# A change to a kernel

A Trainium2 kernel in raw Bass. Each change is traced through the code before it is run; then its result is given, and at the end why.

## The inputs

From the reference program:

~~~python
D_MODEL = 1024
BATCH = 1
SEQ = 512
DEPTH = 1
D_FF = 2816
D_PLE = 256
D_GMLP = D_MODEL
N_SGU_GROUPS = 4
CHUNK = 128
D_POOL = D_MODEL
POOL_WINDOWS = (2, 4, 8, 16)
N_POOL_GROUPS = len(POOL_WINDOWS)
D_IN = 2 * D_GMLP + D_POOL + 2 * D_MODEL
EPS = 1e-6
PLE_DIM = 256
D_MIX = D_MODEL
HEAD_DIM = 64
RMS_EPS = 1e-6
CONV_W = D_MIX // 4
CONV_K = 3
NSA_HEADS = 6
NSA_KV_HEADS = 2
NSA_GROUP = NSA_HEADS // NSA_KV_HEADS
NSA_W = NSA_HEADS * HEAD_DIM
NSA_KV_W = NSA_KV_HEADS * HEAD_DIM
CMP_BLOCK = 32
CMP_STRIDE = 16
SLC_BLOCK = 64
SLC_TOPK = 16
WIN = 512
Q_BLOCK = 128
FORCE_SCORE = 1e4
DIL_PAIRS = ((128, 1), (512, 4), (2048, 16))
DIL_HEADS_PER_PAIR = 2
DIL_HEADS = DIL_HEADS_PER_PAIR * len(DIL_PAIRS)
DIL_W = DIL_HEADS * HEAD_DIM
DIL_BLOCK = 128
IN_SIZES = ((CONV_W,) * 4
            + (NSA_W,) + (NSA_KV_W,) * 6
            + (NSA_HEADS * 3, NSA_W)
            + (DIL_W,) * 4)
D_IN_2 = sum(IN_SIZES)
_drawn_inputs = setup_inputs
def setup_inputs(seed=0):
    out = dict(first_inputs(seed))
    for name, value in second_inputs(seed + 1).items():
        if name != "x":
            out[name + "_2"] = value
    return out
def setup_inputs(seed=0):
    import zlib
    import numpy as np
    out = dict(_drawn_inputs(seed))
    spreads = {}
    factors = {'ffn1_pre_g': 4.346,
     'ffn1_post_g': 6.114,
     'mix_pre_g': 3.965,
     'sgu_norm_g': 23.774,
     'sgu_b': 8.0,
     'pool_scale': 6.094,
     'mix_post_g': 4.649,
     'ffn2_pre_g': 7.28,
     'ffn2_post_g': 8.0,
     'ple_pre_g': 8.0,
     'ple_post_g': 5.193,
     'norm_mix_2': 3.697,
     'conv_b_2': 34.098,
     'cmp_pe_2': 3.257,
     'p_2': 4.297,
     'w_ple_gate_2': 6.116,
     'w_ple_proj_2': 4.275}
    for name, (base, spread) in spreads.items():
        noise = np.random.default_rng([zlib.crc32(name.encode()), seed]).standard_normal(out[name].shape)
        drawn = base * np.exp(spread * noise) if base else spread * noise
        out[name] = __import__('jax').numpy.asarray(drawn.astype(out[name].dtype))
    for name, factor in factors.items():
        out[name] = (out[name] * factor).astype(out[name].dtype)
    return out
~~~

## The kernel

This version passes the check below. Parts that the changes do not touch are left out, as marked.

~~~python
from contextlib import ExitStack
import concourse.bass as bass
from concourse import mybir
F32 = mybir.dt.float32
F32R = mybir.dt.float32r
BF16 = mybir.dt.bfloat16
ALU = mybir.AluOpType
ACT = mybir.ActivationFunctionType
AX = mybir.AxisListType.X
T = 512
D = 1024
FF = 2816
KD = D // 128
NEG = -1.0e30
EPS = 1e-6
NRAW = 3
NSPLIT = 3
AHEAD = 2
COLS = [("ffn1_pre_g", 8), ("ffn1_post_g", 8), ("mix_pre_g", 8), ("sgu_norm_g", 8), ("pool_scale", 8),
        ("mix_post_g", 8), ("ffn2_pre_g", 8), ("ffn2_post_g", 8), ("ple_pre_g", 8), ("ple_post_g", 8),
        ("norm_mix_2", 8), ("norm_final_2", 8), ("conv_w_2", 6), ("conv_b_2", 2)]
class Queue:
    def __init__(self, sem):
        self.sem, self.count, self.items, self.met = sem, 0, [], {}
    def put(self, make, *after, inc=True):
        waits = []
        for tok in flat(after):
            key = tok[0].name
            if self.met.get(key, 0) < tok[1]:
                self.met[key] = tok[1]
                waits.append(tok)
        self.items.append((waits, make, self.sem if inc else None))
        if inc:
            self.count += 1
            return (self.sem, self.count)
        return None
    def run(self, eng):
        for waits, make, sem in self.items:
            for s, v in waits:
                eng.wait_ge(s, v)
            ins = make(eng)
            if sem is not None:
                ins.then_inc(sem, 1)
def flat(toks):
    for t in toks:
        if t is None:
            continue
        if isinstance(t, list):
            yield from flat(t)
        else:
            yield t
def now(*toks):
    last = {}
    for s, v in flat(toks):
        if s.name not in last or last[s.name][1] < v:
            last[s.name] = (s, v)
    return list(last.values())
class Ring:
    def __init__(self, aps):
        self.aps, self.free, self.at = aps, [[] for _ in aps], 0
    def take(self):
        i = self.at % len(self.aps)
        self.at += 1
        return i, self.aps[i], self.free[i]
class Operand:
    def __init__(self, hi, lo, first=0):
        self.hi, self.lo, self.first = hi, lo, first
        n = hi.shape[1]
        self.ready = [[] for _ in range(n)]
        self.early = [[] for _ in range(n)]
        self.war = [[] for _ in range(n)]
def two_blocks(nc, a, out):
    ctx = ExitStack()
    with ctx:
        def sem(name):
            return ctx.enter_context(nc.semaphore(name))
        base, top = 16512, 229344
        place = {"at": base}
        def at(name, shape, dt, offset):
            return nc.alloc_sbuf_tensor_at(name, shape, dt, offset=offset)
        def sb(name, shape, dt):
            n = 1
            for s in shape[1:]:
                n *= s
            n *= 2 if dt == BF16 else 4
            o = place["at"]
            place["at"] = o + (n + 31) // 32 * 32
            assert place["at"] <= top, (name, place["at"] - top)
            return at(name, shape, dt, o), o
# ... lines 90 to 96 left out
        f, f_o = sb("f", [128, KD, T], F32)
        raw, _ = sb("raw", [128, NRAW, 1024], F32)
        whi, _ = sb("whi", [128, NSPLIT, 1024], F32R)
        wlo, _ = sb("wlo", [128, NSPLIT, 1024], F32R)
# ... lines 101 to 158 left out
        G = [ctx.enter_context(nc.psum_tensor(f"G{i}", [128, T], F32)) for i in range(4)]
        X = [ctx.enter_context(nc.psum_tensor(f"X{i}", [128, T], F32)) for i in range(4)]
        gfree = [[] for _ in range(4)]
        xfree = [[] for _ in range(4)]
        pe, dve, sca, pool, sp = (Queue(sem(n)) for n in ("s_pe", "s_dve", "s_act", "s_pool", "s_sp"))
        raw_sem = [sem(f"s_raw{i}") for i in range(NRAW)]
        s_out = sem("s_out")
        n_sem = [0]
        def load(q, dst, src, *after):
            n_sem[0] += 1
            s = sem(f"s_ld{n_sem[0]}")
            q.put(lambda e: e.dma_start(dst, src).then_inc(s, 16), *after, inc=False)
            return (s, 16)
        def mm(o, lhs, rhs, start, stop, *after, inc=False):
            return pe.put(lambda e: e.matmul(o, lhs, rhs, start=start, stop=stop), *after, inc=inc)
        def tr(o, i, idn, *after, inc=False):
            return pe.put(lambda e: e.transpose(o, i, idn), *after, inc=inc)
        def act(o, i, fn, *after, **kw):
            return sca.put(lambda e: e.activation(o, i, fn, **kw), *after)
        def copy(q, o, i, *after):
            if q is sca:
                return act(o, i, ACT.Copy, *after)
            return q.put(lambda e: e.tensor_copy(o, i), *after)
        def tt(q, o, i0, i1, op, *after):
            return q.put(lambda e: e.tensor_tensor(o, i0, i1, op), *after)
        def stt(o, i0, s, i1, op0, op1, *after):
            return dve.put(lambda e: e.scalar_tensor_tensor(o, i0, s, i1, op0, op1), *after)
        def ts(q, o, i, s1, s2, op0, op1, *after):
            if s2 is None:
                return q.put(lambda e: e.tensor_scalar(o, i, s1, None, op0), *after)
            return q.put(lambda e: e.tensor_scalar(o, i, s1, s2, op0, op1), *after)
        def red(o, i, op, *after, **kw):
            return dve.put(lambda e: e.tensor_reduce(o, i, AX, op, **kw), *after)
        def rec(o, i, *after):
            return dve.put(lambda e: e.reciprocal(o, i), *after)
# ... lines 194 to 196 left out
        units = []
        split_done, pe_done = [], []
        sent = [0]
        raw_count = [0] * NRAW
        raw_tok = []
        def add_units(pieces_of, nk, wid):
            first = len(units)
            for k0 in range(0, nk, 2):
                units.append((pieces_of(k0, min(2, nk - k0)), min(2, nk - k0), wid))
            return (first, nk, wid)
        def plain(w, parts, row0=0):
            def pieces(k0, n):
                o, got = 0, []
                for c0, c1 in parts:
                    src = w[row0 + k0 * 128:row0 + (k0 + n) * 128, c0:c1].rearrange("(k p) c -> p k c", p=128)
                    got.append((0, 128, 0, n, o, c1 - c0, src))
                    o += c1 - c0
                return got
            return pieces
        def send(j):
            pieces, nk, wid = units[j]
            s = j % NRAW
            after = split_done[j - NRAW] if j >= NRAW else []
            v = raw[:, s, 0:nk * wid].rearrange("p (k c) -> p k c", k=nk)
            for p0, p1, k0, n, o, c, src in pieces:
                dst = v[p0:p1, k0:k0 + n, o:o + c] if o is not None else c(v[p0:p1, k0])
                sp.put(lambda e, dst=dst, src=src: e.dma_start(dst, src).then_inc(raw_sem[s], 16), after, inc=False)
                raw_count[s] += 16
            raw_tok.append((raw_sem[s], raw_count[s]))
        def split(j):
            pieces, nk, wid = units[j]
            n = nk * wid
            r, d = j % NRAW, j % NSPLIT
            used = pe_done[j - NSPLIT] if j >= NSPLIT else None
            hi = act(whi[:, d, 0:n], raw[:, r, 0:n], ACT.Copy, raw_tok[j], used)
            split_done.append([hi])
            lows.append((j, wlo[:, d, 0:n], raw[:, r, 0:n], whi[:, d, 0:n].bitcast(F32), [hi, raw_tok[j], used]))
        lows = []
        def low_parts():
            while lows:
                j, o, w, hi, after = lows.pop(0)
                split_done[j].append(tt(dve, o, w, hi, ALU.subtract, after))
        reach = [0]
        def ahead(n):
            low_parts()
            while len(split_done) <= min(n + reach[0], len(units) - 1):
                while sent[0] <= min(len(split_done) + NRAW - 1, len(units) - 1):
                    low_parts()
                    send(sent[0])
                    sent[0] += 1
                split(len(split_done))
        background = []
        def pump():
            while background:
                try:
                    next(background[0])
                    return
                except StopIteration:
                    background.pop(0)
        def drain_background():
            while background:
                pump()
        def gemm(group, x, tiles, by_token=False, order=None, pumps=(), hooks=None, ks=None):
            first, nk, wid = group
            done = [None] * tiles
            order = order or list(range(tiles))
            for u in range(0, nk, 2):
                n = first + u // 2
                ahead(n)
                if lows and lows[0][0] <= n:
                    low_parts()
                d = n % NSPLIT
                kn = min(2, nk - u)
                tok = None
                for ti, m in enumerate(order):
                    for kk in range(kn):
                        k = ks[u + kk] if ks else u + kk
                        wv = [w[:, d, kk * wid:(kk + 1) * wid] for w in (whi, wlo)]
                        xv = [v[:, x.first + k, :] for v in (x.hi, x.lo)]
                        for wi, xi in ((0, 0), (1, 0), (0, 1)):
                            if by_token:
                                o, lhs, rhs = G[m][:, 0:wid], xv[xi][:, m * 128:(m + 1) * 128], wv[wi]
                            else:
                                lhs = wv[wi][:, m * 128:(m + 1) * 128]
                                o, rhs = G[m][:, :], xv[xi]
                            s, e = u + kk == 0 and wi + xi == 0, u + kk == nk - 1 and xi == 1
                            inc = (kk == kn - 1 and xi == 1) and (u + kk == nk - 1 or ti == tiles - 1)
                            tok = mm(o, lhs, rhs, s, e, split_done[n], (x.ready if xi else x.early)[x.first + k],
                                     gfree[m] if s else None, inc=inc)
                            if e:
                                done[m] = tok
                    low_parts()
                    if ti in pumps:
                        pump()
                    if hooks and (u, ti) in hooks:
                        hooks[u, ti]()
                pe_done.append(tok)
            for k in range(nk):
                x.war[x.first + k] = [pe_done[-1]]
            return done
        at_bank = [0]
        def gemm_tile(n):
            b = at_bank[0] % 2
            at_bank[0] += 1
            ahead(n)
            d = n % NSPLIT
            for k in range(KD):
                for wi, xi in ((0, 0), (1, 0), (0, 1)):
                    w, x = (whi, wlo)[wi][:, d, k * 128:(k + 1) * 128], (XO.hi, XO.lo)[xi][:, k, :]
                    s, e = k == 0 and wi + xi == 0, k == KD - 1 and xi == 1
                    t = mm(G[b][:, :], w, x, s, e, split_done[n], (XO.ready if xi else XO.early)[k], gfree[b] if s else None, inc=e)
                if k % 2:
                    pump()
                if k == 3:
                    low_parts()
            pe_done.append(t)
            for k in range(KD):
                XO.war[k] = [t]
            return b, t
        def split_tile(i, t, tok, x, k):
            hi = act(x.hi[:, k, :], t, ACT.Copy, tok, x.war[k])
            lo = tt(dve, x.lo[:, k, :], t, x.hi[:, k, :].bitcast(F32), ALU.subtract, hi, x.war[k])
            x.early[k], x.ready[k] = [hi], [hi, lo]
            if i is not None:
                tmps.free[i] = [lo]
        XO, AO, BO = Operand(xh, xl), Operand(ah, al), Operand(bh, bl)
        PO = Operand(bh, bl, 4)
        A = a
        plan = {}
        def ffn_units(name, wg, wu, wd):
            for hf, (g0, g1) in enumerate(((0, 6), (6, 11))):
                for g in range(g0, g1):
                    c = g * 256
                    def pieces(k0, n, c=c):
                        return [(0, 128, 0, n, o, 256,
                                 w[k0 * 128:(k0 + n) * 128, c:c + 256].rearrange("(k p) c -> p k c", p=128))
                                for o, w in ((0, wg), (256, wu))]
                    plan[name, "gu", g] = add_units(pieces, KD, 512)
                for c in range(2):
                    plan[name, "dn", hf, c] = add_units(plain(wd, [(c * 512, c * 512 + 512)], g0 * 256),
                                                        2 * (g1 - g0), 512)
        def two(name, w, nk, c0=0):
            for c in range(2):
                plan[name, c] = add_units(plain(w, [(c0 + c * 512, c0 + c * 512 + 512)]), nk, 512)
        def inter(names):
            for c in range(2):
                for name, w, nk, c0 in names:
                    plan[name, c] = add_units(plain(w, [(c0 + c * 512, c0 + c * 512 + 512)]), nk, 512)
        ffn_units("ffn1", A["ffn1_w_gate"][0], A["ffn1_w_up"][0], A["ffn1_w_down"][0])
        win = A["w_in"][0]
        two("v", win, KD, D)
        two("u", win, KD, 0)
        two("c", win, KD, 2 * D)
        inter([("ga", win, KD, 3 * D), ("oa", A["w_out_a"][0], KD, 0)])
        inter([("gb", win, KD, 4 * D), ("ob", A["w_out_b"][0], KD, 0)])
        two("wo", A["w_o"][0], KD)
        ffn_units("ffn2", A["ffn2_w_gate"][0], A["ffn2_w_up"][0], A["ffn2_w_down"][0])
        for name, c in (("pp", 0), ("pg", 0), ("pg", 1), ("pp", 1)):
            w, nk = (A["ple_w_proj"][0], 2) if name == "pp" else (A["ple_w_gate"][0], KD)
            plan[name, c] = add_units(plain(w, [(c * 512, c * 512 + 512)]), nk, 512)
        w2 = A["w_in_2"][0]
        for name, parts in (("dq", [(2578, 2962)]), ("dk", [(2962, 3346)]), ("dv", [(3346, 3730)]),
                            ("vg", [(1792, 1920), (2048, 2194)])):
            plan[name] = add_units(plain(w2, parts), KD, sum(c1 - c0 for c0, c1 in parts))
        def column(*parts):
            o, got = 0, []
            for c0, c1 in parts:
                got.append((0, 128, 0, KD, o, c1 - c0, w2[:, c0:c1].rearrange("(k p) c -> p k c", p=128)))
                o += c1 - c0
            units.append((got, KD, 128))
            return len(units) - 1
        def pair_column(c0, r_):
            return column(*[(c0 + 192 * g + 64 * r_, c0 + 192 * g + 64 * r_ + 64) for g in range(2)])
        tiles_in = [(("q", r_), pair_column(1024, r_)) for r_ in range(3)]
        tiles_in += [(("kv", n), column((c, c + 128))) for n, c in enumerate((1408, 1536, 1664, 1920))]
        tiles_in += [(("nz", r_), pair_column(2194, r_)) for r_ in range(3)]
        tiles_in += [((n, m), column((c + 128 * m, c + 128 * m + 128))) for n, c in (("b", 0), ("c", 256))
                     for m in range(2)]
        tiles_in += [((n, m), column((c + 128 * m, c + 128 * m + 128))) for m in range(2)
                     for n, c in (("h", 512), ("z", 768))]
        tiles_in += [(("dz", m), column((3730 + 128 * m, 3858 + 128 * m))) for m in range(3)]
        wout2 = A["w_out_2"][0]
        out2_k = [0, 1, 2, 3, 5, 6, 7, 4]
        def wout_pieces(c0):
            def rows(p0, p1, k, r0):
                return (p0, p1, k, 1, 0, 512, wout2[r0:r0 + p1 - p0, c0:c0 + 512].rearrange("p (k c) -> p k c", k=1))
            def pieces(k0, n):
                got = []
                for i, k in enumerate(out2_k[k0:k0 + n]):
                    if 2 <= k < 5:
                        got += [rows(64 * g, 64 * g + 64, i, 256 + 192 * g + 64 * (k - 2)) for g in range(2)]
                    else:
                        got.append(rows(0, 128, i, k * 128))
                return got
            return pieces
        for c in range(2):
            plan["out2", c] = add_units(wout_pieces(c * 512), KD, 512)
        inter([("pg2", A["w_ple_gate_2"][0], KD, 0), ("pp2", A["w_ple_proj_2"][0], 2, 0)])
        xrow = f[:, :, :].rearrange("p k t -> p (k t)").rearrange("p (i c) -> p i c", i=4)
        grow = tmp_t[0:8, 3, 0:128]
        g_tok = load(sp, grow, A["ffn1_pre_g"][0].rearrange("(a c) -> a c", c=128))
        x_tok = []
        for n in range(4):
            x_tok.append(load(sp, xrow[:, :, n * 256:(n + 1) * 256],
                              A["x"][0].rearrange("(i p) c -> p i c", p=128)[:, :, n * 256:(n + 1) * 256]))
            if n < 3:
                send(n)
                sent[0] += 1
        colat, r = {}, 0
        for name, n in COLS:
            colat[name] = r
            r += n
        def col(name, m):
            return cols[:, colat[name] + m:colat[name] + m + 1]
        k1 = pool.put(lambda e: e.memset(ident[:, :], 0.0))
        k_id = pool.put(lambda e: e.affine_select(out=ident[:, :], in_=ident[:, :], compare_op=ALU.not_equal, fill=1.0,
                                                  base=0, pattern=[[-1, 128]], channel_multiplier=1), k1)
        k_ones = pool.put(lambda e: e.memset(ones[:, :], 1.0))
        k_eps = pool.put(lambda e: e.memset(eps[:, :], EPS))
        k_g = tr(X[2][:, 0:8], grow, ident[0:8, 0:8], g_tok, k_id, inc=True)
        k_cols = copy(dve, cols[:, 0:8], X[2][:, 0:8], k_g)
        xfree[2] = [k_cols]
        tmps.free[3] = [k_g]
        def lo(k):
            XO.ready[k] = [stt(XO.lo[:, k, :], h[:, k, :], col("ffn1_pre_g", k), XO.hi[:, k, :].bitcast(F32), ALU.mult,
                               ALU.subtract, XO.early[k])]
        h_tok = [None] * KD
        f_tok = [None] * KD
        def turn(k):
            b = k % 2
            for i in range(4):
                t = tr(X[b][:, i * 128:(i + 1) * 128], xrow[:, i, k * 128:(k + 1) * 128], ident[:, :],
                       x_tok[k // 2], k_id, xfree[b], inc=(i == 3))
            h_tok[k] = copy(dve, h[:, k, :], X[b][:, :], t)
            xfree[b] = [h_tok[k]]
            XO.early[k] = [act(XO.hi[:, k, :], h[:, k, :], ACT.Copy, h_tok[k], k_cols, scale=col("ffn1_pre_g", k))]
            f_tok[:] = [[t] for _ in range(KD)]
        for k in range(4):
            turn(k)
            if k:
                lo(k - 1)
            if k == 1:
                split(0)
            if k == 2:
                low_parts()
        lo(3)
        hs = [h[:, m, :] for m in range(KD)]
        fs = [f[:, m, :] for m in range(KD)]
        def sqrt_soon():
            act(lnr[:, 0:1], eps[:, 0:1], ACT.Sqrt, k_eps)
        class Sums:
            def __init__(self):
                self.first, self.acc, self.k_acc = True, None, None
            def gather(self, tile, tok):
                if self.acc is None:
                    self.ai, self.acc, fr = acts.take()
                    self.k_acc = act(self.acc, tile, ACT.Square, tok, fr)
                    return
                i, s, fr = sqs.take()
                k = act(s, tile, ACT.Square, tok, fr)
                self.k_acc = tt(pool, self.acc, self.acc, s, ALU.add, k, self.k_acc)
                sqs.free[i] = [self.k_acc]
            def gathered(self, last=False):
                acts.free[self.ai] = [self.total(self.acc, self.k_acc, last)]
            def add(self, tile, tok, last=False, ring=sqs):
                i, s, fr = ring.take()
                ring.free[i] = [self.total(s, act(s, tile, ACT.Square, tok, fr), last)]
            def total(self, s, k, last):
                for i in range(4):
                    self.t = mm(X[0][:, i:i + 1], s[:, i * 128:(i + 1) * 128], ones[:, 0:1], self.first and i == 0,
                                last and i == 3, k, k_ones, xfree[0] if self.first else None, inc=(i == 3))
                self.first = False
                return self.t
            def factor(self):
                k = act(rtok[:, :], X[0][:, 0:4], ACT.Sqrt, self.t, k_eps, rtok_free[0], bias=eps[:, 0:1],
                        scale=1.0 / D)
                xfree[0] = [k]
                self.rt = rec(rtok[:, :], rtok[:, :], k)
                rtok_free[0] = [self.rt]
            def diagonal(self):
                self.si, self.s, fr = sqs.take()
                self.dg = []
                for i in range(4):
                    o, r = self.s[:, i * 128:(i + 1) * 128], rtok[:, i:i + 1]
                    if i % 2:
                        self.dg.append(act(o, ident[:, :], ACT.Copy, self.rt, fr, scale=r))
                    else:
                        self.dg.append(ts(dve, o, ident[:, :], r, None, ALU.mult, None, self.rt, fr))
                rtok_free[0] = now(self.dg)
            def spread(self):
                for i in range(4):
                    t = mm(X[1][:, i * 128:(i + 1) * 128], ones[:, :], self.s[:, i * 128:(i + 1) * 128], True, True,
                           self.dg[i], xfree[1], inc=(i == 3))
                sqs.free[self.si] = [t]
                return t
        rtok_free = [None]
        class Stats(Sums):
            def tile(self, m):
                self.gather(hs[m], h_tok[m])
            def hooks(self):
                def last():
                    self.gathered(True)
                    self.factor()
                    self.diagonal()
                def end():
                    t = self.spread()
                    self.k = copy(dve, rpre[:, :], X[1][:, :], t)
                    xfree[1] = [self.k]
                return {(6, 0): last, (6, 2): end}
        def operand_hi(m, gain, tok):
            XO.early[m] = [act(XO.hi[:, m, :], hs[m], ACT.Copy, tok, k_cols, XO.war[m], scale=gain)]
        def operand_lo(m, gain):
            k = stt(XO.lo[:, m, :], hs[m], gain, XO.hi[:, m, :].bitcast(F32), ALU.mult, ALU.subtract, XO.early[m],
                    XO.war[m])
            XO.ready[m] = [k]
        class First(Stats):
            def pair(self, k):
                turn(k)
                split(len(split_done))
                turn(k + 1)
                lo(k)
                low_parts()
                lo(k + 1)
            def all(self):
                self.pair(6)
                reach[0] = AHEAD
                for m in range(KD):
                    self.tile(m)
            def hooks(self):
                return {(0, 0): lambda: self.pair(4), (2, 1): self.all, **Stats.hooks(self)}
        class Post(Sums):
            def __init__(self):
                Sums.__init__(self)
                self.toks = [None] * KD
                self.between = lambda: None
                self.k = None
            def tile(self, j, tok):
                self.toks[j] = tok
                if j < 4:
                    self.gather(fs[j], tok)
                else:
                    self.add(fs[j], tok, j == KD - 1, sqs if j < 6 else acts)
            def hooks(self):
                return {(6, 0): self.gathered}
            def factors(self):
                self.factor()
                self.diagonal()
            def along(self):
                self.k = self.spread()
            def end(self, gain, then):
                if self.k is None:
                    self.factors()
                    self.along()
                k = self.k
                st = Stats()
                for m in range(KD):
                    s = stt(fs[m], fs[m], gain(m), X[1][:, :], ALU.mult, ALU.mult, k, self.toks[m], k_half)
                    h_tok[m] = tt(dve, hs[m], hs[m], fs[m], ALU.add, s, h_tok[m])
                    f_tok[m] = [h_tok[m]]
                    operand_hi(m, col(then, m), h_tok[m])
                    st.tile(m)
                    if m == 0:
                        self.between()
                    if m:
                        operand_lo(m - 1, col(then, m - 1))
                    if m == 4:
                        ahead(len(split_done) - AHEAD)
                    if m == 5:
                        low_parts()
                operand_lo(KD - 1, col(then, KD - 1))
                xfree[1] = [s]
                return st
        def ffn(name, st, post_n, then, pumps=(), fill=None):
            hid = lambda i: (AO, i) if i < 8 else (BO, i - 8)
            toks = [None] * KD
            post = Post()
            for hf, (g0, g1) in enumerate(((0, 6), (6, 11))):
                for g in range(g0, g1):
                    done = gemm(plan[name, "gu", g], XO, 4, order=[0, 2, 1, 3], hooks=st.hooks() if g == 0 else None,
                                pumps=pumps if g else ())
                    made = []
                    for p in range(2):
                        si, s, fr = acts.take()
                        k = tt(dve, s, G[p][:, :], rpre[:, :], ALU.mult, st.k, done[p], fr)
                        gfree[p] = [k]
                        k1 = act(s, s, ACT.Silu, k)
                        i, t, fr = tmps.take()
                        k = tt(dve, t, G[2 + p][:, :], rpre[:, :], ALU.mult, done[2 + p], fr)
                        gfree[2 + p] = [k]
                        k = tt(pool, t, t, s, ALU.mult, k1, k)
                        acts.free[si] = [k]
                        made.append((i, t, k))
                    for p, (i, t, k) in enumerate(made):
                        split_tile(i, t, k, *hid(2 * (g - g0) + p))
                nk = 2 * (g1 - g0)
                both = Both(AO, BO, nk)
                for c in range(2):
                    done = gemm(plan[name, "dn", hf, c], both, 4, hooks=post.hooks() if hf and c else None)
                    if hf and c:
                        sqrt_soon()
                    def take(m, hf=hf, c=c, done=done):
                        j = 4 * c + m
                        if hf == 0:
                            toks[j] = act(fs[j], G[m][:, :], ACT.Copy, done[m], f_tok[j])
                        else:
                            toks[j] = tt(dve, fs[j], G[m][:, :], fs[j], ALU.add, done[m], toks[j])
                        gfree[m] = [toks[j]]
                        if hf:
                            post.tile(j, toks[j])
                    if fill and hf and c:
                        fill(take, post)
                    else:
                        for m in range(4):
                            take(m)
                both.close()
            return post.end(lambda m: half[:, 8 * post_n + m:8 * post_n + m + 1], then)
        class Both:
            def __init__(self, p, q, n):
                self.p, self.q, self.n, self.first = p, q, n, 0
                self.early, self.ready = p.early + q.early, p.ready + q.ready
                self.war = [None] * 16
                self.hi, self.lo = Pair(p.hi, q.hi), Pair(p.lo, q.lo)
            def close(self):
                for k in range(self.n):
                    (self.p if k < 8 else self.q).war[k % 8] = self.war[k]
        class Pair:
            def __init__(self, p, q):
                self.p, self.q = p, q
            def __getitem__(self, at):
                return self.p[at] if at[1] < 8 else self.q[:, at[1] - 8, :]
        k_idb = k_inv = k_mc = k_mb = k_md = k_cm = k_half = k_wst = sgb_t = pw_t = None
        def prepare():
            nonlocal k_idb, k_inv, k_mc, k_mb, k_md, k_cm, k_half, k_wst, sgb_t, pw_t, k_cols
            ti, rows, fr = tmps.take()
            g_toks = []
            for name, n in COLS:
                src = A[name][0].rearrange("k (a c) -> (k a) c", c=128) if name == "conv_w_2" else \
                    (A[name] if name == "norm_final_2" else A[name][0]).rearrange("(a c) -> a c", c=128)
                g_toks.append(load(sp, rows[colat[name]:colat[name] + n, 0:128], src, fr))
            ws_t = load(pool, wsr[:, :, :], A["sgu_w"][0].rearrange("g t s -> t g s"))
            sgb_t = load(pool, sgub[:, :, :].rearrange("p g t -> p (g t)"),
                         A["sgu_b"].rearrange("a g t -> a (g t)").partition_broadcast(128))
            pw_t = load(pool, poolw[:, :, :, :], A["pool_w"][0].rearrange("g (k p) d -> p g k d", p=128))
            for g in range(4):
                k_ws = pool.put(lambda e, g=g: e.affine_select(out=wsr[:, g, :], in_=wsr[:, g, :], pattern=[[-1, 128]],
                                                               channel_multiplier=1, compare_op=ALU.is_ge, fill=0.0,
                                                               base=0), ws_t)
            k_idb = copy(pool, identb[:, :], ident[:, :], k_id)
            for t in range(15):
                k_inv = pool.put(lambda e, t=t: e.memset(inv[:, t:t + 1], 1.0 / (t + 1)))
            yield
            yield
            yield
            k_g = tr(X[2][:, 0:104], rows[0:104, 0:128], ident[0:104, 0:104], g_toks, xfree[2], inc=True)
            k_cols = copy(dve, cols[:, :], X[2][:, 0:104], k_g)
            xfree[2] = [k_cols]
            tmps.free[ti] = [k_g]
            k_half = [ts(dve, half[:, 8 * n:8 * n + 8], cols[:, colat[w]:colat[w] + 8], 0.5, None, ALU.mult, None,
                         k_cols) for n, w in enumerate(("ffn1_post_g", "ffn2_post_g"))]
            yield
            for g in range(4):
                t = tr(X[2][:, g * 128:(g + 1) * 128], wsr[:, g, :], ident[:, :], k_ws, xfree[2], inc=(g == 3))
            k_wst = copy(dve, wst[:, :, :].rearrange("p g s -> p (g s)"), X[2][:, :], t)
            xfree[2] = [k_wst]
            yield
            zero = scr[:, 0, 0:128]
            k_z = pool.put(lambda e: e.memset(zero, 0.0))
            keep = dict(compare_op=ALU.is_ge, fill=NEG, base=0)
            k_mc = pool.put(lambda e: e.affine_select(out=mcaus[:, :], in_=zero, pattern=[[-1, 128]],
                                                      channel_multiplier=1, **keep), k_z)
            k_mb = pool.put(lambda e: e.affine_select(out=mband[:, 0, :], in_=zero, pattern=[[1, 128]],
                                                      channel_multiplier=-1, **keep), k_z)
            k_mb = copy(pool, mband[:, 1, :], mcaus[:, :], k_mc)
            zc = scr[:, 0, 0:124].rearrange("p (i n) -> p i n", i=4)
            k_cm = pool.put(lambda e: e.affine_select(out=mcmp[:, :, :], in_=zc, pattern=[[128, 4], [-16, 31]],
                                                      channel_multiplier=1, compare_op=ALU.is_ge, fill=NEG, base=-31), k_z)
            k_md = []
            for n, (d, md) in enumerate(((4, md4), (16, md16))):
                o = scr[0:d, 1, n * 128:n * 128 + 128].rearrange("p (a b) -> p a b", b=d)
                kz = pool.put(lambda e, o=o: e.memset(o, 0.0))
                ko = pool.put(lambda e, o=o, d=d: e.affine_select(out=o, in_=o, compare_op=ALU.not_equal, fill=1.0, base=0,
                                                                  pattern=[[0, 128 // d], [1, d]],
                                                                  channel_multiplier=-1), kz)
                oh = scr[0:d, 1, n * 128:n * 128 + 128]
                kp = mm(X[3][:, n * 128:n * 128 + 128], oh, oh, True, True, ko, inc=True)
                mt = scr[:, 0, 128 + n * 128:256 + n * 128]
                kd = ts(dve, mt, X[3][:, n * 128:n * 128 + 128], -1.0, -NEG, ALU.add, ALU.mult, kp)
                k0 = copy(pool, md[:, 0, :], mt, kd)
                k_md.append(pool.put(lambda e, md=md, mt=mt: e.affine_select(
                    out=md[:, 1, :], in_=mt, pattern=[[-1, 128]], channel_multiplier=1, **keep), kd))
                xfree[3] = [kd]
            for k in range(4):
                BO.war[k] = now(t, k_md, k_cm, kp)
            yield
        background.append(prepare())
        st = ffn("ffn1", First(), 0, "mix_pre_g", pumps=(3,))
        k_ln = [None] * 4
        v_tok = [[None, None] for _ in range(4)]
        for c in range(2):
            done = gemm(plan["v", c], XO, 4, by_token=True, hooks=st.hooks() if c == 0 else None)
            for i in range(4):
                v = vtok[:, i, c * 512:(c + 1) * 512]
                v_tok[i][c] = act(v, G[i][:, :], ACT.Gelu_apprx_tanh, done[i], f_tok, st.rt, scale=rtok[:, i:i + 1])
                gfree[i] = [v_tok[i][c]]
                k_bn = dve.put(lambda e, i=i, c=c, v=v: e.bn_stats(bnst[:, i, c, :], v), v_tok[i][c])
        rtok_free[0] = now(rtok_free, v_tok)
        for i in range(4):
            k_ag = dve.put(lambda e, i=i: e.bn_aggr(mv[:, i, :], bnst[:, i, :, :]), k_bn)
        k = act(lnr[:, :], mv[:, :, 1], ACT.Sqrt, k_ag, k_eps, bias=eps[:, 0:1])
        k_lr = rec(lnr[:, :], lnr[:, :], k)
        for i in range(4):
            k_ln[i] = ts(dve, vtok[:, i, :], vtok[:, i, :], mv[:, i, 0:1], lnr[:, i:i + 1], ALU.subtract, ALU.mult,
                         k_lr, v_tok[i])
        def sgu(j, si, u, k_u):
            b = 1 + j % 2
            for i in range(4):
                t = mm(X[b][:, i * 128:(i + 1) * 128], vtok[:, i, j * 128:(j + 1) * 128], wst[:, j // 2, :],
                       True, True, k_ln, k_wst, xfree[b], inc=(i == 3))
            ti, s, fr = tmps.take()
            bb = sgub[:, j // 2, :].unsqueeze(1).to_broadcast([128, 4, 128])
            k = stt(s.rearrange("p (i t) -> p i t", i=4), X[b][:, :].rearrange("p (i t) -> p i t", i=4),
                    col("sgu_norm_g", j), bb, ALU.mult, ALU.add, t, sgb_t, fr)
            xfree[b] = [k]
            k = tt(pool, s, s, u, ALU.mult, k, k_u)
            acts.free[si] = [k]
            split_tile(ti, s, k, AO, j)
            k_sgu[0] = t
            yield
# ... lines 725 to 753 left out
        def windows(c):
            for m in range(4):
                j = 4 * c + m
                gi = j // 2
                w = 2 << gi
                lo, src, k = 0, cpad[:, m, :], [k_c[m], k_csum[0]]
                for n in range(gi + 1):
                    dst, sh = csum[:, n % 2, :], 1 << n
                    lo += sh
                    k = [tt(pool, dst[:, lo:528], src[:, lo:528], src[:, lo - sh:528 - sh], ALU.add, k)]
                    src = dst
                yield
# ... lines 766 to 787 left out
        def gated(gname, oname, x, use, st, hooks=({}, {}), soon=False):
            for c in range(2):
# ... lines 790 to 812 left out
                for m in range(4):
# ... lines 814 to 817 left out
                    acts.free[si] = [k]
                while later:
                    later.pop(0)()
        later = []
        def use_a(j, ps, s, toks):
            y_tok[j] = tt(dve, fs[j], ps, s, ALU.mult, toks, k_cend, k_sgu)
            return y_tok[j]
        def use_b(j, ps, s, toks):
            ti, t, fr = tmps.take()
            k0 = tt(dve, t, ps, s, ALU.mult, toks, fr)
            k = tt(pool, t, t, fs[j], ALU.add, k0, y_tok[j])
            f_tok[j] = [k]
            tmps.free[ti] = None
            later.append(lambda: split_tile(ti, t, k, AO, j))
            return k0
# ... lines 833 to 835 left out
        for c in range(2):
# ... lines 837 to 839 left out
            for m in range(4):
# ... lines 841 to 843 left out
                post.tile(j, k)
        st = post.end(lambda m: col("mix_post_g", m), "ffn2_pre_g")
        def embed(k_p, *after):
            for k in range(2):
                for i in range(4):
                    t = tr(X[3][:, i * 128:(i + 1) * 128], prow[:, i, k * 128:(k + 1) * 128], ident[:, :],
                           k_p, xfree[3], inc=(i == 3))
                ti, s, fr = tmps.take()
                kc = copy(dve, s, X[3][:, :], t, fr)
                xfree[3] = [kc]
                PO.war[4 + k] = now(*after)
                split_tile(ti, s, kc, PO, 4 + k)
                yield
            BO.war[6] = BO.war[7] = [t]
# ... lines 858 to 861 left out
            def rest():
                take(2)
                take(3)
                post.factors()
# ... lines 866 to 868 left out
            def store_e():
                for m in range(4):
                    k_e[m] = act(emb[:, m, :], G[m][:, :], ACT.Copy, done[m])
                    gfree[m] = [k_e[m]]
# ... lines 873 to 875 left out
        def use_p(j, ps, s, tk):
            if ps is None:
                ps = emb[:, j, :]
            k = tt(dve, fs[j], ps, s, ALU.mult, tk, f_tok, k_e)
            post.tile(j, k)
            return k
# ... lines 882 to 885 left out
        def store(done, dst, *after, scale=None):
            got = []
            for m, d in enumerate(dst):
                got.append(stt(d, G[m][:, :], scale[m] if scale else 1.0, rpre[:, :], ALU.mult, ALU.mult, st.k, done[m],
                               *after))
                gfree[m] = [got[-1]]
            return got
# ... lines 893 to 906 left out
        def stats(n):
            o = n_stat[0]
            n_stat[0] += n
            assert o + n <= 256
            return stat[:, o:o + n]
        class Bank:
            def __init__(self, ap, free, i):
                self.ap, self.of, self.i = ap, free, i
            @property
            def free(self):
                return self.of[self.i]
            @free.setter
            def free(self, toks):
                self.of[self.i] = toks
# ... lines 921 to 924 left out
        def turn(name, banks):
            turns[name] += 1
            return banks[turns[name] % len(banks)]
        def qk(q, k, k0, i, masks, nm, den, *after):
            bank = turn("s", s_banks)
# ... lines 930 to 932 left out
            for mi, (o, mw, m) in enumerate(masks):
                t = mm(bank.ap[:, o:o + mw], identb[:, :], m, False, mi == len(masks) - 1,
                       k_idb, k_mc, k_mb, k_md, inc=(mi == len(masks) - 1))
            k1 = red(nm, bank.ap[:, 0:n], ALU.max, t, k_stat, negate=True)
            pi, p, fr = prbs.take()
# ... lines 938 to 940 left out
        def turn_p(pi, p, nb, k, q):
            bank = turn("t", t_banks)
            for b in range(nb):
                t = tr(bank.ap[:, b * 128:(b + 1) * 128], p[:, b * 128:(b + 1) * 128], ident[:, :], k, bank.free,
                       inc=(b == nb - 1))
            prbs.free[pi] = [t]
            ti, o, fr = ptrs.take()
            kc = copy(q, o[:, 0:nb * 128], bank.ap[:, 0:nb * 128], t, fr)
            bank.free = [kc]
            return ti, o, kc
        k_od = [None] * 4
        def dilated():
# ... lines 953 to 969 left out
            def combine(s):
                st = state[s]
                nM, r_ = st["s"][:, 0:1], st["s"][:, 1:2]
                k = red(nM, st["nm"], ALU.min, [p[3] for p in st["p"]])
                k = act(st["w"], st["nm"], ACT.Exp, k, bias=nM, scale=-1.0)
                k = tt(dve, st["dw"], st["den"], st["w"], ALU.mult, k)
                k = red(r_, st["dw"], ALU.add, k)
                k = rec(r_, r_, k)
                k = ts(dve, st["w"], st["w"], r_, None, ALU.mult, None, k)
                st["k"] = [ts(dve, p[1], p[1], st["w"][:, gi:gi + 1], None, ALU.mult, None, k)
                           for gi, p in enumerate(st["p"])]
            def weigh(n):
                i, j, gi = items[n]
                bank = o_banks[i % len(o_banks)]
                ti, o, kc = turned.pop(n)
                nb = state[n // 3]["p"][gi][2]
# ... lines 986 to 999 left out
            yield
            for n in range(len(items)):
                s, gi = n // 3, n % 3
                if gi == 2 and s + 1 < 8:
                    combine(s + 1)
                pi, p, nb, _ = state[s]["p"][gi]
                turned[n] = turn_p(pi, p, nb, state[s]["k"][gi], dve if n % 2 else sca)
                if n + 4 < len(items):
                    scores(n + 4)
                if n:
                    weigh(n - 1)
                yield
            weigh(len(items) - 1)
        def sigmoid(dst, src, *after):
            k = act(dst, src, ACT.Exp, *after, scale=-1.0)
            return rec(dst, dst, ts(dve, dst, dst, 1.0, None, ALU.add, None, k))
# ... lines 1016 to 1086 left out
            def finish():
                k1 = red(dn, pc, ALU.add, k)
                k1 = ts(dve, dn, dn, 1e-30, None, ALU.max, None, k1)
                k1 = rec(dn, dn, k1)
                gc = gates[:, :, :].rearrange("p i (n b) -> p (i n) b", b=3)[:, :, 0]
                k1 = tt(dve, dn, dn, gc, ALU.mult, k1, k_gt)
                k_pc[0] = [tt(dve, pc, pc, bc(dn), ALU.mult, k1), k_vc]
                for n in range(KD):
                    AO.war[n] = now(k_od, k_b2, k_pe, k_pc[0])
            k_pc.append(finish)
        def sparse():
# ... lines 1098 to 1101 left out
            def scores(n):
                r_, i, g, b = items[n]
                nm, den = stats(1), stats(1)
                sl = slice(64 * g, 64 * g + 64)
                state[n] = (den, *qk(qn[sl, r_, :], kvn[sl, 2 + b, :], 0, i, [(128 * i, 128, mcaus[:, :])], nm, den,
                                     k_q, k_kv))
            def scale(n):
                r_, i, g, b = items[n]
                den, pi, p, nb, k = state[n]
                c = (g * 3 + r_) * 3 + 1 + b
                k = rec(den, den, k)
                scaled[n] = ts(dve, p, p, den, gates[:, i, c:c + 1], ALU.mult, ALU.mult, k, k_gt)
            def coarse(n):
                r_, _, g, _ = items[n]
                bank = turn("t", t_banks)
                for i in range(4):
                    t = tr(bank.ap[0:31, i * 128:(i + 1) * 128], pcmp[:, i * 6 + g * 3 + r_, 0:31], ident[:, :],
                           k_pc[0], bank.free, inc=(i == 3))
                pct_tok[g] = copy(sca, sq_t[0:31, g, :], bank.ap[0:31, :], t, pct_free[g])
                bank.free = [pct_tok[g]]
# ... lines 1122 to 1151 left out
            yield
            for n in range(len(items)):
                if n + 1 < len(items):
                    scale(n + 1)
                if n + 2 < len(items) and items[n + 2][1] == 0 and items[n + 2][3] == 0:
                    coarse(n + 2)
                turned[n] = turn_p(*state.pop(n)[1:4], scaled.pop(n), dve if n % 2 else sca)
                if n + 3 < len(items):
                    scores(n + 3)
                if n:
                    weigh(n - 1)
                yield
            weigh(len(items) - 1)
            sqs.free = [pct_free[0], pct_free[1]]
        def attention():
            yield from dilated()
            yield from compress()
            yield from sparse()
# ... lines 1170 to 1181 left out
        def store_tile(n, dst, *after, scale=1.0):
            b, t = gemm_tile(n)
            gfree[b] = [stt(dst, G[b][:, :], scale, rpre[:, :], ALU.mult, ALU.mult, st.k, t, *after)]
            return gfree[b][0]
        for (name, m), n in tiles_in:
# ... lines 1187 to 1212 left out
            for last_tile, other, first in ((("z", 1), "h", 0), (("dz", 2), None, 5)):
# ... lines 1214 to 1223 left out
                elif other and (name, m) == ("dz", 0):
                    while later:
                        later.pop(0)()
        drain_background()
        while later:
            later.pop(0)()
        k_all = now(k_pc[0], AO.ready, list(kept[n, m] for n in "bch" for m in range(2)))
# ... lines 1231 to 1241 left out
        class Final(Sums):
            def __init__(self):
                Sums.__init__(self)
                self.gained = []
            def tile(self, j):
                if j < 4:
                    self.gather(hs[j], h_tok[j])
                else:
                    self.add(hs[j], h_tok[j], j == KD - 1, sqs if j < 6 else acts)
                self.gained.append(ts(dve, fs[j], hs[j], col("norm_final_2", j), None, ALU.mult,
                                      None, h_tok[j], k_att))
            def hooks(self):
                return {(6, 0): self.gathered}
        last = Final()
        def use_p2(j, ps, s, tk):
            ti, t, fr = tmps.take()
            k0 = tt(dve, t, ps, s, ALU.mult, tk, fr)
            h_tok[j] = tt(dve, hs[j], hs[j], t, ALU.add, k0, h_tok[j], XO.ready[j])
            tmps.free[ti] = [h_tok[j]]
            last.tile(j)
            return k0
# ... lines 1263 to 1282 left out
        def _(e):
            sp.run(e)
            e.wait_ge(s_out, 16 * KD)
        @block.gpsimd
        def _(e):
            pool.run(e)
        @block.vector
        def _(e):
            dve.run(e)
        @block.scalar
        def _(e):
            sca.run(e)
        @block.tensor
        def _(e):
            pe.run(e)
_INS = ["x", "p", "ffn1_pre_g", "ffn1_w_gate", "ffn1_w_up", "ffn1_w_down", "ffn1_post_g", "mix_pre_g", "w_in",
# ... lines 1299 to 1302 left out
_OUTS = [((1, 512, 1024), "float32")]
def kernel(**inputs):
# ... lines 1305 to 1310 left out
    for name in _INS:
        v = _np.ascontiguousarray(inputs[name])
        arrays[f"in_{name}_dram"] = v
        args[name] = nc.dram_tensor(f"in_{name}_dram", v.shape, _mybir.dt.from_np(v.dtype), kind="ExternalInput").ap()
    outs = []
    for i, (shape, dtype) in enumerate(_OUTS):
        dt = _mybir.dt.from_np(_np.dtype(dtype))
        outs.append(nc.dram_tensor(f"out_{i}_dram", shape, dt, kind="ExternalOutput").ap())
# ... lines 1319 to 1322 left out
~~~

## The check

Each version is built for the chip and then run in the instruction-level simulator with its race detector on. The run must end, and the outputs must be finite and agree with the reference within bounds. A version can fail by a data race, a semaphore race, a deadlock, NaN or inf, wrong values, a read of memory that it has not written, or a refusal by the build. The simulator fills memory that was never written with NaN and refuses most reads of bytes that still belong to an earlier tile. The race detector takes semaphore waits and drains, with what follows from them, as order. Queue order serves between TensorE's matmuls and transposes, except in the row-tile case below; on another engine it does not order a compute instruction's write after an earlier compute instruction's read, whatever the distance. It also counts as data races, when nothing orders them, two engines on one PSUM bank and 32-partition quadrant, reads included; two matmuls from different row tiles of one tiling mode into one bank and quadrant; and two Pool instructions in which different Q7 cores both read or both write the same 16 partitions, the cores being counted from each operand's start partition. A wait on an engine's compute instruction covers its earlier compute instructions. Most reads of SBUF or PSUM bytes last written under another tensor's name are refused, padding included.

## Change 1, to the kernel above

~~~diff
--- before.py
+++ after.py
@@ -422,6 +422,10 @@
                                ALU.subtract, XO.early[k])]
         h_tok = [None] * KD
         f_tok = [None] * KD
+        def split_send():
+            split(len(split_done))
+            send(sent[0])
+            sent[0] += 1
         def turn(k):
             b = k % 2
             for i in range(4):
@@ -435,11 +439,12 @@
             turn(k)
             if k:
                 lo(k - 1)
-            if k == 1:
-                split(0)
+            if k in (1, 3):
+                split_send()
             if k == 2:
                 low_parts()
         lo(3)
+        low_parts()
         hs = [h[:, m, :] for m in range(KD)]
         fs = [f[:, m, :] for m in range(KD)]
         def sqrt_soon():
@@ -512,16 +517,16 @@
         class First(Stats):
             def pair(self, k):
                 turn(k)
-                split(len(split_done))
                 turn(k + 1)
                 lo(k)
+                split_send()
+                lo(k + 1)
                 low_parts()
-                lo(k + 1)
+                for m in range(k - 4, k) if k == 4 else range(4, KD):
+                    self.tile(m)
             def all(self):
                 self.pair(6)
                 reach[0] = AHEAD
-                for m in range(KD):
-                    self.tile(m)
             def hooks(self):
                 return {(0, 0): lambda: self.pair(4), (2, 1): self.all, **Stats.hooks(self)}
         class Post(Sums):
~~~

### Trace

1. The diff, hunk by hunk.
 - Hunk 1 adds `split_send`: `split(len(split_done))`, then `send(sent[0])`, then the counter. It touches `raw`, `whi`, `lows`, `raw_sem`, ACT and SP.
 - Hunk 2 replaces `split(0)` at k == 1 by `split_send()` at k == 1 and k == 3, and adds a `low_parts()` after `lo(3)`.
 - Hunk 3 moves the split in `First.pair` behind both turns and `lo(k)`, makes it a `split_send()`, puts `low_parts()` after `lo(k + 1)`, and takes the `self.tile` calls into `pair`.
 - Hunk 4 (same diff block) removes the tile loop from `all`.

2. The units concerned. The first group is `plan["ffn1", "gu", 0]`, added first, so its units are 0 to 3, each with nk = 2 and wid = 512. A unit has two pieces (gate and up) and fills all 1024 columns of its `raw` slot. The slot is `j % NRAW`, so units 0, 3 and 6 share slot 0, 1 and 4 share slot 1, and 2 and 5 share slot 2. `send(0..2)` run in the x load loop, so `sent[0]` is 3 when the turns begin and each `raw_sem` has a target of 32.

3. Unit counts under the new calls.
 - k == 1: split(0), send(3).
 - k == 3: split(1), send(4).
 - `pair(4)`, hook (0, 0): split(2), send(5).
 - `pair(6)`, hook (2, 1): split(3), send(6).
 
 In each call `split_done[j - NRAW]` exists, since the split of that very unit has just appended it. `raw_tok[3]` exists when split(3) runs, and `pe_done[0]` exists because unit 0's loop has finished by u = 2. No index error arises.

4. `send` takes its wait from `after = split_done[j - NRAW] if j >= NRAW else []`, and hands it to `sp.put(..., after, inc=False)`. `Queue.put` walks `flat(after)` at once and fixes the waits in `self.items`. A token appended to the list later does not reach an item already put. The question is what `split_done[0]` holds when send(3) is called.

5. `split(0)` runs `hi = act(whi..., raw[:, r, 0:n], ACT.Copy, raw_tok[j], used)` and `split_done.append([hi])`. The second reader of the raw slot, the subtract, is only recorded: `lows.append((j, wlo[:, d, 0:n], raw[:, r, 0:n], ...))`. It is emitted by `low_parts`, whose line is `split_done[j].append(tt(dve, o, w, hi, ALU.subtract, after))`. Between `split` and `send` in `split_send` there is no `low_parts()`. So at send(3) `split_done[0]` is `[hi]`, and the DVE token is missing.

6. The consequence at k == 1. Both DMAs of unit 3 write `raw[:, 0, 0:1024]` and wait only on ACT's `hi` of unit 0. The subtract of unit 0 reads `raw[:, 0, 0:1024]` on VectorE. It is put at k == 2, after `turn(2)` and `lo(1)`, and waits for `hi` too. The two thus start from the same event, one on the SP queue and one on the DVE queue. Could anything earlier on the SP queue close this? The printed puts before it are the loads and sends 0 to 2, none of which waits on VectorE. Could the subtract be covered through `hi`? `hi` precedes it, so a wait on `hi` says nothing of it.

7. The comparison with the old order. In `ahead` the lines are `low_parts()`, then `send(sent[0])`: the flush before the send puts the subtract's token in `split_done` first. Formerly unit 3 was sent only there, after the low part of unit 0 had been emitted. `split_send` bypasses that flush. The Trainium skill's overview says engines run in parallel and synchronise only through semaphores, and that unsynchronised access to one memory is a hazard, so the DMA write and the VectorE read are unordered.

8. The later trips repeat it. At k == 3 send(4) waits on `[hi]` of unit 1 while its subtract is emitted by the new `low_parts()` after `lo(3)`. In `pair(4)` send(5) precedes the subtract of unit 2, emitted after `lo(5)`. In `pair(6)` send(6) writes slot 0 with only `hi` of unit 3, ahead of the subtract of unit 3.

9. Semaphores. The DVE subtract also waits `raw_tok[0]`, which is `raw_sem[0] >= 32`, while unit 3's DMAs may be raising it to 64. `hi` waited for 32 before unit 3 could be issued, and the subtract's first listed wait is `hi`, so 32 is already there when the second wait is reached. The increments of unit 3 are unordered with that wait, which leaves a lesser possibility of a semaphore complaint beside the data race, from the same missing token.

10. Would values be wrong as well? If the DMA lands before the subtract, `wlo` of unit 0 becomes unit 3's weights minus unit 0's rounded part. That depends on timing, since the subtract waits behind a transpose copy and `lo(1)`; the missing order does not.

11. The moved tiles. `pair(4)` runs tiles 0 to 3, whose `h_tok` comes from the opening loop; `pair(6)` runs `range(4, KD)` after turns 4 to 7. All eight are gathered once, in order, before hook (6, 0) calls `self.gathered(True)`. `gather` uses ACT, Pool, `acts` and `sqs`, with tokens on each, and touches no PSUM bank. That move closes.

12. Deadlock. split(3) on ACT waits on `pe_done[0]` and unit 3's DMA; the DMA waits on unit 0's `hi`, which waits only on its load. PE's unit 0 needs unit 0's subtract, which the flush at k == 2 emits. The operands for u = 4 and u = 6 are produced by hooks put earlier than their matmuls. No cycle shows.

13. Weighing. The unordered pair is the DMA write of unit 3 into `raw` slot 0 against the VectorE read of unit 0's low part. It exists on every schedule, since no wait links them, and it recurs at units 4, 5 and 6. A semaphore complaint on `raw_sem[0]` ranks below it, and wrong values are only possible. The forecast is that the race detector reports a data race on `raw`.

Verdict before the run: it fails with a data race (chance of passing: 4 in 100).

### Result

The version failed with a data race.

~~~text
RaceCondition: Single-core race (core 0)
READ(raw_57) without proper synchronization with prior op WRITE(raw_57) that updates s_raw0 to 48, but this READ only waited on s_raw0 >= 32. The prior op is SDMA packets on HWDGE queue of SP (qSPDynamicHW) engines 0,1,2,3,4,5,6,7,8,9,10,11,12,13,14,15 (#11 on engine 0).
Prior Instruction I-130 :  SP DMACopy wait:S[s_act]>=3 out=[dt.float32@raw_57_set:[[3072, 128], [512, 2], [1, 256]]] in=[dt.float32@in_ffn1_w_gate_dram_set+2162688:[[2816, 128], [360448, 2], [1, 256]]] queue=qSPDynamicHW mode=Copy oob_is_err=True cce_op=AluOpType.bypass single_packet=False ant_dge_precooked=True  update:S[s_raw0]+=16
Current Instruction I-1518 : DVE TensorTensor wait:S[s_raw0]>=32 out=[dt.float32r@wlo_59_set:[[3072, 128], [1, 1024]]] in=[dt.float32@raw_57_set:[[3072, 128], [1, 1024]], dt.float32@whi_58_set:[[3072, 128], [1, 1024]]] op=AluOpType.subtract  update:S[s_dve]++1
~~~

## Trying a fix

Steps 5 and 6 found it. I-130 is unit 3's gate DMA, raising s_raw0 from 32 to 48 after only s_act>=3, unit 0's `hi`; I-1518 is unit 0's subtract. `send` needs that subtract's token first; a flush inside `split_send` covers all four calls.

~~~diff
--- before.py
+++ after.py
@@ -425,4 +425,5 @@
         def split_send():
             split(len(split_done))
+            low_parts()
             send(sent[0])
             sent[0] += 1
~~~

Units 3 to 6 now wait for both readers of their `raw` slot, so their increments also follow the subtract's semaphore wait. Each subtract needs only its load, its `hi` and, for unit 3, `pe_done[0]`, whose producers are already queued, so no cycle shows. Later flushes find `lows` empty. The moved tiles keep their tokens and order; a small risk remains in left-out buffer placements. Chance of passing: 93 in 100.

The patched version passed the check.

The pass confirms that both readers of a `raw` slot now precede its refill; the patched version was not run on a chip. It cures the fault, and the wait that it adds to each of these refills is the missing one. It gives up the later place of the subtracts, as in `pair`, where they now come before `lo(k + 1)`. "Later flushes find `lows` empty" holds only until `ahead(2)`, which still splits unit 4 and fills `lows`. `ahead` needs no mending.

## Why change 1 failed

The deciding rule comes from the code and the message: a refill of a raw slot must be ordered after both readers, `hi` on ScalarE and the subtract on VectorE, and `Queue.put` fixes the waits when it is called. Before the change, `ahead` flushed with `low_parts()` before each of its sends. The Trainium skill's overview page calls unsynchronised access a real hazard, so a chip is exposed too; whether a DMA lands early there was not run.

The trace in hindsight. The forecast was right, and steps 5 and 6 decided it. One slip: step 1 says "Hunk 4", but the diff prints three hunks and the loop's removal is in the third.

Step 9's "lesser possibility of a semaphore complaint" is unfounded. Unit 3's DMAs wait on `hi` of unit 0, which waited for `raw_sem[0] >= 32`. Their increments are thus ordered after those that the subtract's wait counted, and for a wait for at least a count that is safe. The fault is the data race on `raw` alone.

Step 8's repeats at units 4, 5 and 6 are not named in the message; the patched version flushes before those sends as well, so it has none of them. Step 11's closure of the moved tiles agrees with the patched version, which keeps that move.

To carry over. When a buffer refill is moved to a new call site and its waits are copied at the moment of queuing, check that every reader of the old contents, deferred ones included, has already put its token in the list, or is covered by a token there that follows it.
